# A change to a kernel

A Trainium2 kernel in raw Bass for eight cores. Each change is traced through the code before it is run; then its result is given, and at the end why.

## The inputs

From the reference program:

~~~python
D_MODEL = 2048
BATCH = 1
SEQ = 512
DEPTH = 1
GRID_W = 64
CTX_LEN = 256
MIX_WIDTH = D_MODEL
HG_WIDTH = MIX_WIDTH // 2
DA_WIDTH = MIX_WIDTH - HG_WIDTH
HG_EXPAND = 128
HG_HEADS = HG_WIDTH // HG_EXPAND
HG_CHUNK = 64
DA_HEAD_DIM = 64
DA_V_DIM = 2 * DA_HEAD_DIM
DA_HEADS = DA_WIDTH // DA_V_DIM
Q_BLOCK = 128
ROPE_BASE = 10000.0
PEER_HEADS = 8
PEER_NKEYS = 128
PEER_EXPERTS = PEER_NKEYS * PEER_NKEYS
PEER_QDIM = 256
PEER_TOPK = 16
PEER_BLOCK = 128
RMS_EPS = 1e-6
IN_WIDTHS = (HG_WIDTH,) * 5 + (DA_WIDTH,) * 3
IN_COLS = sum(IN_WIDTHS)
IN_SPLITS = tuple(int(s) for s in np.cumsum(IN_WIDTHS)[:-1])
kernel_name = 'hybrid_hgrn2_diffattn_peer_block'
F32 = jnp.float32
_drawn_inputs = setup_inputs
def setup_inputs(seed: int = 0) -> dict:
    key = jax.random.key(seed)
    ks = jax.random.split(key, 22)
    L = DEPTH
    def nrm(k, shape, s):
        return jax.random.normal(k, shape, jnp.float32) * s
    return {
        'x': nrm(ks[0], (BATCH, SEQ, D_MODEL), 1.0),
        'c': nrm(ks[1], (BATCH, D_MODEL), 1.0),
        'ctx': nrm(ks[2], (BATCH, CTX_LEN, D_MODEL), 1.0),
        'c_ctx': nrm(ks[3], (D_MODEL,), 1.0),
        'w_ada': nrm(ks[4], (L, D_MODEL, 6 * D_MODEL), 0.5 * D_MODEL ** -0.5),
        'b_ada': nrm(ks[5], (L, 6 * D_MODEL), 0.01),
        'norm1_g': 1.0 + nrm(ks[6], (L, D_MODEL), 0.1),
        'w_in': nrm(ks[7], (L, D_MODEL, IN_COLS), D_MODEL ** -0.5),
        'hg_gamma': nrm(ks[8], (L + 1, 2, HG_WIDTH), 0.5),
        'hg_norm_g': 1.0 + nrm(ks[9], (L, HG_WIDTH), 0.1),
        'da_lambda_q1': nrm(ks[10], (L, DA_HEAD_DIM), 0.1),
        'da_lambda_k1': nrm(ks[11], (L, DA_HEAD_DIM), 0.1),
        'da_lambda_q2': nrm(ks[12], (L, DA_HEAD_DIM), 0.1),
        'da_lambda_k2': nrm(ks[13], (L, DA_HEAD_DIM), 0.1),
        'da_subln_g': 1.0 + nrm(ks[14], (L, DA_WIDTH), 0.1),
        'w_out': nrm(ks[15], (L, MIX_WIDTH, D_MODEL), MIX_WIDTH ** -0.5),
        'norm2_g': 1.0 + nrm(ks[16], (L, D_MODEL), 0.1),
        'peer_w_query': nrm(ks[17], (L, D_MODEL, PEER_HEADS * PEER_QDIM), D_MODEL ** -0.5),
        'peer_sub_keys': nrm(ks[18], (L, PEER_HEADS, 2, PEER_NKEYS, PEER_QDIM // 2), (PEER_QDIM // 2) ** -0.5),
        'peer_u': nrm(ks[19], (L, PEER_EXPERTS, D_MODEL), D_MODEL ** -0.5),
        'peer_v': nrm(ks[20], (L, PEER_EXPERTS, D_MODEL), 0.5),
        'final_norm_g': 1.0 + nrm(ks[21], (D_MODEL,), 0.1),
    }
def setup_inputs(seed=0):
    import zlib
    import numpy as np
    out = dict(_drawn_inputs(seed))
    spreads = {}
    factors = {'b_ada': 3.645,
     'hg_gamma': 6.391,
     'hg_norm_g': 3.222,
     'da_lambda_q1': 8.0,
     'da_lambda_q2': 3.856,
     'da_subln_g': 2.776}
    for name, (base, spread) in spreads.items():
        noise = np.random.default_rng([zlib.crc32(name.encode()), seed]).standard_normal(out[name].shape)
        drawn = base * np.exp(spread * noise) if base else spread * noise
        out[name] = __import__('jax').numpy.asarray(drawn.astype(out[name].dtype))
    for name, factor in factors.items():
        out[name] = (out[name] * factor).astype(out[name].dtype)
    return out
~~~

## The kernel

This version passes the check below. Parts that the changes do not touch are left out, as marked.

~~~python
import math
from contextlib import ExitStack
import numpy as np
import concourse.bass as bass
from concourse import mybir
F32 = mybir.dt.float32
F32R = mybir.dt.float32r
U8 = mybir.dt.uint8
U32 = mybir.dt.uint32
ALU = mybir.AluOpType
ACT = mybir.ActivationFunctionType
AX = mybir.AxisListType
CORES = 8
P = 128
D = 2048
KT = D // P
SEQ = 512
CTX = 256
TOK = SEQ + CTX
# ... lines 20 to 24 left out
HEADS = 8
# ... lines 26 to 31 left out
WIDE = 1024
LEVELS = 6
LAM_INIT = 0.8 - 0.6 * math.exp(0.0)
TOPK = 16
NKEYS = 128
EXPERTS = NKEYS * NKEYS
HALF_HEADS = HEADS // 2
PICKS = HALF_HEADS * TOPK
RING = 12
# ... lines 41 to 54 stand in the diff
    return HALVES.index((n, j))
def done_with(n):
    return half_of(n, 1) + 1
def load_half(sp, k, dram, m):
    if m >= len(HALVES):
        return
    if m >= RAWS:
        sp.wait_ge(k.z["used"], m - RAWS + 1)
    n, j = HALVES[m]
    sp.dma_start(k.raw[m % RAWS][:], dram["w_head"][n, :, j * HALF:(j + 1) * HALF]).then_inc(k.raw_in[m % RAWS], 16)
def split_high(nc, act, k, m):
    if m >= len(HALVES):
        return
    act.wait_ge(k.raw_in[m % RAWS], 16 * (m // RAWS) + 16)
    if m >= HIGHS:
        act.wait_ge(k.z["used"], m - HIGHS + 1)
    nc.scalar.activation(k.hi[m % HIGHS][:], k.raw[m % RAWS][:], ACT.Copy).then_inc(k.z["hi"], 1)
def split_low(nc, dve, k, m):
    if m >= len(HALVES):
        return
    dve.wait_ge(k.z["hi"], m + 1)
    nc.vector.tensor_tensor(k.lo[m % RAWS][:], k.raw[m % RAWS][:], k.hi[m % HIGHS][:].bitcast(F32), ALU.subtract).then_inc(k.z["lo"], 1)
# ... lines 77 to 88 stand in the diff
    else:
        tok = lambda h, kt: h[:, kt, 0:SEQ]
        dst = lat
    for kt in kts:
        w = slice(kt % 8 * P, (kt % 8 + 1) * P)
        if ready is not None:
            pe.wait_ge(ready, 2 * kt + 2)
        mm(dst, hi[:, w], tok(k.h_hi, kt), start=kt == 0, stop=False)
# ... lines 97 to 109 stand in the diff
    def __init__(self, first, groups, pattern):
        assert sum(pattern) == KT
        self.first, self.groups, self.pattern = first, groups, pattern
    def at(self, b):
        j, s = divmod(b, len(self.pattern))
        if b < 0 or j >= self.groups:
            return range(0)
        before = KT * j + sum(self.pattern[:s])
        return range(before, before + self.pattern[s])
# ... lines 119 to 125 stand in the diff
            if j:
                sp.wait_ge(z["acc"], 17 * j)
            sp.dma_start(bias[:], dram["b_ada2"][:, (self.first + j) * WIDE:(self.first + j + 1) * WIDE]).then_inc(bias_in, 16)
        if i >= len(st):
            sp.wait_ge(z["acc"], 17 * ((i - len(st)) // KT) + (i - len(st)) % KT + 1)
        sp.dma_start(st[i % len(st)][:], dram["w_ada2"][self.first + j, kt]).then_inc(st_in[i % len(st)], 16)
    def product(self, nc, dve, k, z, st, st_in, acc, bias, bias_in, i):
        v = nc.vector
        j, kt = divmod(i, KT)
        dve.wait_ge(st_in[i % len(st)], 16 * (i // len(st)) + 16)
        w, c = st[i % len(st)], k.c_act[:, kt, 0:1]
        if kt == 0:
            if j:
                dve.wait_ge(z["mod_sum"], 2 * j)
            v.tensor_scalar(acc[:], w[:], c, None, ALU.mult).then_inc(z["acc"], 1)
        else:
            dve.wait_ge(z["acc"], 17 * j + kt)
            v.scalar_tensor_tensor(acc[:], w[:], c, acc[:], ALU.mult, ALU.add).then_inc(z["acc"], 1)
        if kt == KT - 1:
            dve.wait_ge(z["acc"], 17 * j + KT)
            dve.wait_ge(bias_in, 16 * j + 16)
            v.tensor_tensor(acc[0:1, :], acc[0:1, :], bias[:], ALU.add).then_inc(z["acc"], 1)
    def store(self, nc, act, dram, z, bank, read, mrow, j, half):
        done = 2 * j + half
        act.wait_ge(z["mod_sum"], done + 1)
        if done:
            act.wait_ge(z["mod_stored"], 16 * done)
        nc.scalar.activation(mrow[:], bank[0:1, :], ACT.Copy).then_inc(read, 1)
WIDE_GATES = Wide(0, 6, (2, 2, 2, 2, 2, 2, 2, 2, 0, 0))
MOD1_CHUNKS = ADA1 // 4
STAGES = 6
LIGHT_STAGES = 2
def load_light(sp, k, dram, l):
# ... lines 159 to 165 stand in the diff
        sem = lambda n: k.semaphore(nc, n, passing=True)
        kz = k.z
# ... lines 168 to 180 left out
        S = k.S
# ... lines 182 to 189 left out
        def _(sp):
# ... lines 191 to 196 left out
            for i in range(4 * MOD1_CHUNKS):
# ... lines 198 to 201 left out
                    for dst, name in ((b_ada, "b_ada"), (g1, "norm1_g"), (k.ident, "ident"), (strip_sum, "strip_sum")):
                        sp.dma_start(dst[:], dram[name]).then_inc(z["small_too"], 16)
# ... lines 204 to 212 stand in the diff
                sp.dma_start(k.floor[d][:], dram[name].to_broadcast([P, NEAR])).then_inc(k.floor_in, 16)
            for l in range(LIGHT_STAGES):
                load_light(sp, k, dram, l)
            for i in range(len(k.st)):
                WIDE_GATES.load(sp, dram, None, k.st, k.st_in, k.bias, k.bias_in, i)
# ... lines 218 to 223 left out
        def _(act):
# ... lines 225 to 252 left out
            for m in range(3):
                split_high(nc, act, k, m)
            copy_row(0)
            for q in range(4):
# ... lines 257 to 267 stand in the diff
        @block.vector
        def _(dve):
# ... lines 270 to 302 left out
            def low(t):
                dve.wait_ge(z["h_hi"], 2 * t + 2)
                for j, (lo, hi) in enumerate(KINDS):
                    v.scalar_tensor_tensor(k.h_lo[:, t, lo:hi], x(t, lo, hi), mod[:, shift_of(t), j:j + 1], k.h_hi[:, t, lo:hi].bitcast(F32),
                                           ALU.add, ALU.subtract).then_inc(z["h_lo"], 1)
            for t in range(KT):
                add_squares(t)
            for m in range(3):
                split_low(nc, dve, k, m)
            for q in range(4):
# ... lines 313 to 324 stand in the diff
            pe.wait_ge(z["c_wide"], 1)
            def sum_squares():
                pe.wait_ge(z["ones"], 3)
                pe.wait_ge(z["sqd"], KT)
                mm(ss_ctx, k.ones[:], sums[:, SEQ:TOK], start=True, stop=True)
                mm(ss_lat, k.ones[:], sums[:, 0:SEQ], start=True, stop=True).then_inc(z["ss"], 1)
# ... lines 331 to 345 left out
            def step(q, u):
                quarter_of_unit(nc, pe, k, u, q, ready=z["h_lo"])
            sum_squares()
            for n in range(4 * MOD1_CHUNKS):
                mod_unit(n)
                if n % 4 == 0 and n:
                    turn_row(n // 4 - 1)
                if n in STEPS_AT:
# ... lines 354 to 369 stand in the diff
    with ExitStack() as ctx:
        sb = lambda n, s, d=F32: ctx.enter_context(nc.sbuf_tensor(n, s, d))
        sem = lambda n: k.semaphore(nc, n, passing=True)
        kz, wide = k.z, WIDE_GATES
# ... lines 374 to 376 left out
        whole, turned = sb("whole_tokens", [P, TOK]), sb("turned_tokens", [P, TOK])
        own = sb("h_own", [P, KT, OWN])
        row, sig, raw_part = sb("own_rows", [P, 512]), sb("part_sigmoid", [P, 4 * OWN]), sb("part_raw", [P, 4 * OWN])
        dup = sb("twice_identity1", [P, OWN])
        acc, mrow = sb("mod2_acc", [P, WIDE]), sb("mod2_row", [1, 512])
# ... lines 382 to 387 left out
        lev, diag = sb("levels", [P, LEVELS, 2, OWN]), sb("diag_key", [P, 1, OWN])
        masks, prod = sb("level_masks", [OWN, LEVELS + 1, OWN]), sb("masked", [OWN, (LEVELS + 1) * OWN])
        share = sb("recurrence_weights", [P, SHARE])
# ... lines 391 to 397 stand in the diff
        IN = ((OWN, OWN + NEAR), (OWN + NEAR, OWN + NEAR + P), (OWN + NEAR + P, MINT))
        CONSTS = 16 * 2
        turned_before = lambda *event: TURNED.index(event)
        @block.sync
        def _(sp):
            def load_wide(b):
                for i in wide.at(b):
                    if i >= len(st):
                        wide.load(sp, dram, z, st, s_a, bias, k.bias_in, i)
            def store_share(h):
                sp.wait_ge(z["col"], h + 1)
# ... lines 409 to 419 stand in the diff
                    if l + LIGHT_STAGES < 8 * QUERY_GROUPS:
# ... lines 421 to 423 left out
                    store_share(b // 8 - 1)
# ... lines 425 to 430 stand in the diff
            g = nc.gpsimd
            g.tensor_tensor(own[:], k.h_hi[:, :, 0:OWN].bitcast(F32), k.h_lo[:, :, 0:OWN].bitcast(F32), ALU.add).then_inc(z["own"], 1)
            g.memset(kd[MIN][:, 0:OWN], 0.0)
            g.memset(kd[MAJ][:, 0:OWN + 1], 0.0)
            g.memset(cum_o[:, :, :, 0:1], 0.0).then_inc(z["zero"], 1)
# ... lines 436 to 439 left out
            def keys(h):
# ... lines 441 to 448 left out
            def decayed(h):
                pool.wait_ge(z["key"], h + 1)
                for n, (d, width) in enumerate(((MAJ, TOK), (MIN, MINT))):
                    pool.wait_ge(z["kx"], 2 * h + n + 1)
                    g.tensor_tensor(kd[d][:, OWN:width], kd[d][:, OWN:width], f[d][:, OWN:width], ALU.mult).then_inc(z["kd"], 1)
            def exponents(h):
# ... lines 455 to 460 stand in the diff
                    o = lev[:, l]
# ... lines 462 to 477 left out
        @block.scalar
# ... lines 479 to 485 stand in the diff
                a(k.keep[:, 0:SEQ], k.kb[0], ACT.Copy).then_inc(kz["kb_read"], 1)
            def take_min(h):
                act.wait_ge(kz["used"], done_with(2 * h + 1))
                if h:
                    act.wait_ge(z["kd"], 2 * h)
                a(f_min[:], k.kb[1], ACT.Sigmoid).then_inc(kz["kb_read"], 1)
# ... lines 492 to 516 left out
            def keep_far(h):
                act.wait_ge(z["far"], h + 1)
# ... lines 519 to 527 stand in the diff
                act.dma_start(dram["ht"][t], turned[:]).then_inc(z["turned_out"], 16)
            def level_decays(h):
                act.wait_ge(z["x"], h + 1)
                a(lev[:], lev[:], ACT.Exp).then_inc(z["ex"], 1)
# ... lines 532 to 536 left out
            def folded(g):
# ... lines 538 to 541 left out
                else:
# ... lines 543 to 545 left out
                    a(raw_part[:], part, ACT.Copy).then_inc(z["t_read"], 1)
            def mod2_row(j, half):
                wide.store(nc, act, dram, z, T, z["t_read"], mrow, j, half)
# ... lines 549 to 565 stand in the diff
                    keep_turned(TURNS_AT[b])
# ... lines 567 to 579 left out
        def _(dve):
# ... lines 581 to 638 left out
            def active_part(g):
# ... lines 640 to 652 stand in the diff
                    scans(h)
# ... lines 654 to 665 left out
        def _(pe):
            mm = nc.tensor.matmul
            def light_unit(l):
# ... lines 669 to 674 stand in the diff
                    kt, side = 2 * (l % 8) + t, slice(t * OWN, (t + 1) * OWN)
                    last = mm(M[side, :], own[:, kt], light[l % LIGHT_STAGES][:, t * 512:(t + 1) * 512], start=kt < 2, stop=kt >= KT - 2)
# ... lines 677 to 699 left out
            def levels(h):
# ... lines 701 to 704 left out
                for l in range(LEVELS + 1):
                    x, y = (diag[:, 0], query[:, h]) if l == 0 else (lev[:, l - 1, 0], lev[:, l - 1, 1])
                    last = mm(V[0:OWN, l * OWN:(l + 1) * OWN], x, y, start=True, stop=True)
                last.then_inc(z["lv"], 1)
            def turn_tokens(b):
                t, h = TURNS_AT[b], b // 8
# ... lines 711 to 724 stand in the diff
                    turn_tokens(b)
# ... lines 726 to 741 left out
def low_turned(nc, dve, k, kt):
    dve.wait_ge(k.zt["t_hi"], kt + 1)
    nc.vector.tensor_tensor(k.ht[:, kt, 1], k.ht_raw[:, kt, 1], k.ht[:, kt, 0].bitcast(F32), ALU.subtract).then_inc(k.zt["t_lo"], 1)
def high_shares(nc, act, k, s, t):
    shares = k.share_raw[:].rearrange("p h (t n) -> p h t n", n=OWN)
    nc.scalar.activation(k.share_hi[s][:, :, t], shares[:, :, t], ACT.Copy).then_inc(k.zt["s_hi"], 1)
def low_shares(nc, dve, k, s, t):
# ... lines 749 to 768 stand in the diff
        rot, rtmp, qblk, ex = sb("rope_key", [P, SEQ]), sb("rope_tmp", [P, SEQ]), sb("query_blocks", [P, HEADS, P]), sb("exp", [P, TOK])
        nmx, nb, sums, rinv = (sb(n, [P, HEADS]) for n in ("neg_max", "exp_bias", "exp_sums", "exp_inv"))
        pt, own = sb("attention_weights", [P, SHARE]), sb("h_own_b", [P, KT, OWN])
        st, acc, bias, mrow = [sb(f"ada2_{s}b", [P, WIDE]) for s in range(3)], sb("mod2_acc_b", [P, WIDE]), sb("mod2_bias_b", [1, WIDE]), sb("mod2_row_b", [1, 512])
        qa, dan, S, R, T, M = k.da_query, k.da_gain, k.S, k.R, k.T, k.M
        lights = st + [k.raw[s] for s in SPARE]
        qcos = rot
# ... lines 776 to 787 stand in the diff
                for i in wide.at(b):
                    wide.load(sp, dram, z, st, s_a, bias, z["bias_in"], i)
            def load_gate_light(l):
                if l >= len(lights):
                    sp.wait_ge(z["l_used"], l - len(lights) + 1)
                sp.dma_start(lights[l % len(lights)][:], dram["w_light"][QUERY_GROUPS + l // 8, :, l % 8 * LIGHT:(l % 8 + 1) * LIGHT]).then_inc(s_l[l % len(lights)], 16)
            for dst, src in ((perm, dram["rope_perm"]), (cos, dram["rope_cos"]), (sin, dram["rope_sin"]), (dup, dram["twice_identity"][:, 0:OWN])):
# ... lines 795 to 809 stand in the diff
                if b == KEY_STEPS - 4:
                    for l in range(len(lights), len(lights) + len(st)):
                        load_gate_light(l)
                if b == KEY_STEPS - 3:
                    sp.wait_ge(kz["used"], len(HALVES) - 2)
# ... lines 815 to 825 left out
            sp.wait_ge(z["pt_out"], 16 * HEADS)
            sp.wait_ge(z["mod_stored"], 16 * 2 * wide.groups)
        @block.gpsimd
        def _(pool):
            g = nc.gpsimd
            g.memset(qblk[:], 0.0).then_inc(z["zero"], 1)
# ... lines 832 to 838 stand in the diff
                    pool.wait_ge(z["qblk"], 1)
                g.tensor_tensor(rot[:], key[h % KEYS][:, 0:SEQ], cos[:], ALU.mult).then_inc(z["cos"], 1)
                pool.wait_ge(z["rtmp"], h + 1)
                pool.wait_ge(z["cos"], h + 1)
                g.tensor_tensor(rot[:], rot[:], rtmp[:], ALU.add).then_inc(z["kr"], 1)
                if h == 2:
                    g.tensor_tensor(own[:], k.h_hi[:, :, 0:OWN].bitcast(F32), k.h_lo[:, :, 0:OWN].bitcast(F32), ALU.add).then_inc(z["own"], 1)
        @block.scalar
        def _(act):
            a = nc.scalar.activation
            def take_key(h):
                n = 2 * HEADS + h
                act.wait_ge(kz["used"], done_with(n))
                if h >= KEYS:
# ... lines 853 to 859 stand in the diff
                if h:
                    act.wait_ge(z["pt"], h)
                a(ex[:], S[:, 0:TOK], ACT.Exp, bias=nb[:, h:h + 1], scale=0.125, accum_out=sums[:, h:h + 1]).then_inc(z["e"], 1)
            def keep_weights(h):
                act.wait_ge(z["pt"], h + 1)
# ... lines 865 to 869 left out
            def gate_rows(g):
                act.wait_ge(z["l_used"], 8 * g + 8)
                a(k.gate_rows[:, g], M[:], ACT.Copy).then_inc(z["m_read"], 1)
            def mod2_row(j, half):
                wide.store(nc, act, dram, z, M, z["m_read"], mrow, j, half)
                act.wait_ge(z["m_read"], 2 * j + half + 1)
# ... lines 876 to 884 stand in the diff
                    act.wait_ge(z["lam"], 1)
                    a(lame[:], lams[:], ACT.Exp).then_inc(z["lam"], 1)
                if q == 3 and n < HEAD_UNITS:
                    take_key(n - 2 * HEADS)
                if b == KEY_STEPS:
                    act.wait_ge(z["at_in"], 16 * HEADS)
# ... lines 891 to 904 left out
        def _(dve):
# ... lines 906 to 912 left out
                v.tensor_tensor(rtmp[:], R[:], sin[:], ALU.mult).then_inc(z["rtmp"], 1)
# ... lines 914 to 916 left out
                v.tensor_reduce(nmx[:, col], S[:, 0:TOK], AX.X, ALU.max, negate=True).then_inc(z["mx"], 1)
                dve.wait_ge(z["mx"], h + 1)
                v.tensor_scalar(nb[:, col], nmx[:, col], 0.125, None, ALU.mult).then_inc(z["nb"], 1)
# ... lines 920 to 927 left out
            def prepare():
                dve.wait_ge(z["rotq"], 1)
                v.tensor_tensor(heads_of(rtmp), heads_of(R), own_places(sin), ALU.mult).then_inc(z["qtmp"], 1)
# ... lines 931 to 934 left out
                v.tensor_tensor(qblk[OWN:P, :, OWN:P], heads_of(qcos)[OWN:P], heads_of(rtmp)[OWN:P], ALU.add).then_inc(z["qblk"], 1)
                dve.wait_ge(z["lam_in"], 32)
                v.tensor_tensor(lamp[:], lamv[:, 0:2], lamv[:, 2:4], ALU.mult).then_inc(z["ready"], 1)
                dve.wait_ge(z["ready"], 1)
                v.tensor_reduce(lams[:], lamp[:], AX.X, ALU.add).then_inc(z["lam"], 1)
                dve.wait_ge(z["lam"], 2)
                v.tensor_tensor(neglam[:], lame[:, 1:2], lame[:, 0:1], ALU.subtract).then_inc(z["lam"], 1)
                dve.wait_ge(z["lam"], 3)
                v.tensor_scalar(neglam[:], neglam[:], -LAM_INIT, None, ALU.add).then_inc(z["lam"], 1)
                v.tensor_scalar(dan[:], dan[:], 1.0 - LAM_INIT, None, ALU.mult).then_inc(z["lam"], 1)
                dve.wait_ge(z["lam"], 5)
                v.tensor_copy(comb[0:OWN], dup[0:OWN])
# ... lines 947 to 953 stand in the diff
                    prepare()
                if b - 1 in ROTATED_AT:
                    maxima(ROTATED_AT[b - 1])
                    weights(ROTATED_AT[b - 1])
# ... lines 958 to 966 left out
        @block.tensor
# ... lines 968 to 974 stand in the diff
                    pe.wait_ge(z["qtmp"], 1)
                mm(R[:], perm[:], key[h % KEYS][:, 0:SEQ], start=True, stop=True).then_inc(z["rot"], 1)
            def scores(h):
                pe.wait_ge(z["kr"], h + 1)
# ... lines 979 to 982 left out
            def turned(h):
# ... lines 984 to 993 left out
            def gate_light(l):
                pe.wait_ge(s_l[l % len(lights)], 16 * (l // len(lights)) + 16)
                if l == 0:
                    pe.wait_ge(z["own"], 1)
                if l % 8 == 0:
                    pe.wait_ge(z["m_read"], 2 * wide.groups + l // 8)
                for t in range(2):
                    kt, side = 2 * (l % 8) + t, slice(t * OWN, (t + 1) * OWN)
# ... lines 1002 to 1008 stand in the diff
                    pe.wait_ge(z["const_in"], CONSTS)
                    mm(R[:], perm[:], flat(qa), start=True, stop=True).then_inc(z["rotq"], 1)
                if b - 2 in ROTATED_AT:
                    turned(ROTATED_AT[b - 2])
# ... lines 1013 to 1025 left out
TURNED_OFFSET = 2 * 4 * HEADS * SHARE
def weighted_sums(nc, k, dram):
    with ExitStack() as ctx:
        sb = lambda n, s, d=F32: ctx.enter_context(nc.sbuf_tensor(n, s, d))
        sem = lambda n: k.semaphore(nc, n)
        ht, mix = k.ht, k.mix
        for n, part in (("high", k.share_hi), ("low", k.share_lo)):
            part.append(sb(f"{n}_attention", [P, HEADS, TT, OWN], F32R))
        hi, lo = k.share_hi, k.share_lo
# ... lines 1035 to 1042 left out
        acc = k.psum_a[:, 1024:2048]
        R, U, E, W = (k.psum_b[:, s * 512:(s + 1) * 512] for s in range(4))
# ... lines 1045 to 1084 left out
        def _(act):
# ... lines 1086 to 1091 left out
            def mod2_row(j, half):
                wide.store(nc, act, dram, z, W, z["w_read"], mrow, j, half)
                act.wait_ge(z["w_read"], 2 * j + half + 1)
                lo = (wide.first + j) * WIDE + half * 512
# ... lines 1096 to 1147 left out
        def _(pe):
            mm = nc.tensor.matmul
            def weighted(i):
# ... lines 1151 to 1155 left out
                for t in range(TT):
                    if kt == 0:
                        pe.wait_ge(zt["s_lo"], TT * s + t + 1)
                    turned = [ht[:, kt, j, t * P:(t + 1) * P] for j in range(2)]
# ... lines 1160 to 1212 left out
def ring_unit(n):
    G = D // 512
# ... lines 1215 to 1220 left out
def output_and_experts(nc, k, dram):
    with ExitStack() as ctx:
        sb = lambda n, s, d=F32: ctx.enter_context(nc.sbuf_tensor(n, s, d))
        sem = lambda n: k.semaphore(nc, n)
        HJ = 2 * HALF_HEADS
        G = D // 512
# ... lines 1227 to 1229 left out
        FIRST = PICKS - 12
        ss, ssum, rstd = sb("ss2", [P, 4]), sb("ss2_sum", [P, 1]), sb("rstd2", [P, 1])
        keys, qt = sb("sub_keys", [P, HJ, 2 * NKEYS]), sb("query_turned", [P, G, 2, 2, OWN])
# ... lines 1233 to 1246 left out
        A, B = k.psum_a, k.psum_b
# ... lines 1248 to 1264 left out
        earlier = lambda n: [m for m in range(n) if row_place(m) == row_place(n)]
# ... lines 1266 to 1268 left out
        used = z["used"]
# ... lines 1270 to 1308 left out
        def _(act):
# ... lines 1310 to 1329 left out
            for half in range(2):
                act.wait_ge(z["ht"], half + 1)
                tiles = slice(8 * half, 8 * half + 8)
                turned = B[:, half * 512:(half + 1) * 512].rearrange("p (t n) -> p t n", n=OWN)
# ... lines 1334 to 1418 left out
        def _(dve):
# ... lines 1420 to 1523 left out
            for pick in range(PICKS):
                gathered(PICKS + pick)
                row, acc, w = ring[row_place(PICKS + pick)], y[pick % 2 if pick < FIRST else 1], weight[:, pick:pick + 1]
# ... lines 1527 to 1548 left out
class Shared:
# ... lines 1550 to 1552 left out
    def semaphore(self, nc, name, passing=False):
# ... lines 1554 to 1560 left out
def program(nc, dram):
    with ExitStack() as ctx:
        k = Shared(nc)
        sb = lambda n, s, d=F32, c=ctx: c.enter_context(nc.sbuf_tensor(n, s, d))
# ... lines 1565 to 1569 left out
        with ExitStack() as c1:
            pb = lambda n, banks: c1.enter_context(nc.psum_tensor(n, [P, 512 * banks], F32))
            k.token_place = nc.sbuf_base
            k.h_hi = sb("h_hi", [P, KT, TOK], F32R, c1)
            h_lo_place = nc.sbuf_base
            k.h_lo = sb("h_lo", [P, KT, TOK], F32R, c1)
            k.x = nc.alloc_sbuf_tensor_at("x_all", [P, KT, TOK], F32, offset=h_lo_place)
            raw_place = nc.sbuf_base
            k.raw, k.raw_in = [sb(f"unit_raw{s}", [P, HALF], F32, c1) for s in range(RAWS)], [k.semaphore(nc, f"unit_in{s}", passing=True) for s in range(RAWS)]
            k.lo = [nc.alloc_sbuf_tensor_at(f"unit_low{s}", [P, HALF], F32R, offset=raw_place + s * HALF * 4) for s in range(RAWS)]
            k.hi = [sb(f"unit_high{s}", [P, HALF], F32R, c1) for s in range(HIGHS)]
# ... lines 1581 to 1586 stand in the diff
            k.light_used, k.bias_in, k.floor_in = (k.semaphore(nc, n, passing=True) for n in ("light_used", "ada2_bias_in", "floor_in"))
# ... lines 1588 to 1590 left out
            at = lambda n, shape, offset: nc.alloc_sbuf_tensor_at(n, shape, F32, offset=k.stage_place + 4 * offset)
# ... lines 1592 to 1599 left out
            at = lambda n, shape, d, offset: nc.alloc_sbuf_tensor_at(n, shape, d, offset=k.token_place + offset)
# ... lines 1601 to 1608 left out
        turned = sb("weights_and_turned", [P, TURNED_OFFSET // 4 + KT * 2 * TOK])
# ... lines 1610 to 1612 left out
        k.psum_a, k.psum_b = (ctx.enter_context(nc.psum_tensor(f"p_{n}", [P, 2048], F32)) for n in ("rows", "turned"))
# ... lines 1614 to 1629 left out
def token_order(core):
    reverse = core >= CORES // 2
    own = CORES - 1 - core if reverse else core
    chunks = [own] + [c for c in range(CORES) if c != own]
    lat = np.concatenate([np.arange(c * OWN, (c + 1) * OWN) for c in chunks])
# ... lines 1635 to 1641 left out
def rope_tables(tok):
    feat = np.arange(P)
    n_freq = 16
    inv = 10000.0 ** (-np.arange(n_freq, dtype=np.float32) / n_freq)
# ... lines 1646 to 1657 left out
def layout(inputs):
# ... lines 1659 to 1680 left out
    keys = np.asarray(inputs["peer_sub_keys"][0]).reshape(2, HALF_HEADS, 2, NKEYS, P)
# ... lines 1682 to 1701 left out
    for core in range(CORES):
        lat, cx, own, reverse = token_order(core)
# ... lines 1704 to 1707 left out
        m["floor_min"], m["floor_maj"] = floors(own)
        cores.append(m)
    return cores
def build_program(arrays):
# ... lines 1712 to 1718 stand in the diff
def kernel(**inputs):
    from concourse.bass_utils import run_bass_kernel_spmd
    cores = [{f"in_{name}": v for name, v in m.items()} for m in layout(inputs)]
    nc = build_program({name: (v.shape, v.dtype) for name, v in cores[0].items()})
    r = run_bass_kernel_spmd(nc, cores, core_ids=list(range(CORES)))
    y = np.empty((SEQ, D), np.float32)
    for core in range(CORES):
        y[token_order(core)[0][:OWN]] = np.asarray(r.results[core]["y_own"])
    return y.reshape(1, SEQ, D)
~~~

## The check

Each version is built for the chip and then run in the instruction-level simulator with its race detector on. The run must end, and the outputs must be finite and agree with the reference within bounds. A version can fail by a data race, a semaphore race, a deadlock, NaN or inf, wrong values, a read of memory that it has not written, or a refusal by the build. The simulator fills memory that was never written with NaN and refuses most reads of bytes that still belong to an earlier tile. The race detector takes semaphore waits and drains, with what follows from them, as order. Queue order serves between TensorE's matmuls and transposes, except in the row-tile case below; on another engine it does not order a compute instruction's write after an earlier compute instruction's read, whatever the distance. It also counts as data races, when nothing orders them, two engines on one PSUM bank and 32-partition quadrant, reads included; two matmuls from different row tiles of one tiling mode into one bank and quadrant; and two Pool instructions in which different Q7 cores both read or both write the same 16 partitions, the cores being counted from each operand's start partition. A wait on an engine's compute instruction covers its earlier compute instructions. Most reads of SBUF or PSUM bytes last written under another tensor's name are refused, padding included.

## Change 1, to the kernel above

~~~diff
--- before.py
+++ after.py
@@ -41,14 +41,17 @@
 MIN, MAJ = 0, 1
 SHARE = TT * OWN
 HEAD_UNITS = 3 * HEADS
-OPENING_UNITS = 2
-GATE_UNITS = 18
+AHEAD = (2 * HEADS, 2 * HEADS + 1)
+OPENING = [0, 1]
+GATE_ORDER = list(range(2, 2 * HEADS)) + [2 * HEADS + 2, 2 * HEADS + 3]
+KEY_FIRST = 2 * HEADS + 4
+IN_BANKS = OPENING + GATE_ORDER + list(range(KEY_FIRST, HEAD_UNITS))
 RAWS = 5
 def kind_of(n):
     return ("maj", "min")[n % 2] if n < 2 * HEADS else "key"
 def with_context(n):
-    return sum(kind_of(m) != "min" for m in range(n))
-HALVES = [(n, j) for j in range(2) for n in range(OPENING_UNITS)] + [(n, j) for n in range(OPENING_UNITS, HEAD_UNITS) for j in range(2)]
+    return sum(kind_of(m) != "min" for m in IN_BANKS[:IN_BANKS.index(n)])
+HALVES = [(n, j) for j in range(2) for n in OPENING + list(AHEAD)] + [(n, j) for n in IN_BANKS[len(OPENING):] for j in range(2)]
 HALF = UNIT // 2
 HIGHS = 3
 def half_of(n, j):
@@ -77,12 +80,15 @@
 def quarter_of_unit(nc, pe, k, n, q, ready=None):
     mm = nc.tensor.matmul
     m = half_of(n, q // 2)
-    hi, lo, lat, ctx = k.hi[m % HIGHS], k.lo[m % RAWS], k.kb[n % 2], k.kc[:, 0:CTX]
+    hi, lo = k.hi[m % HIGHS], k.lo[m % RAWS]
+    ahead, place = n in AHEAD, 0 if n in AHEAD else IN_BANKS.index(n)
+    lat, ctx = (k.ahead_lat[n % 2], k.ahead_ctx[n % 2]) if ahead else (k.kb[n % 2], k.kc[:, 0:CTX])
+    opens = n != AHEAD[1]
     kts = range(4 * q, 4 * q + 4)
     if q % 2 == 0:
         pe.wait_ge(k.z["lo"], m + 1)
-    if q == 0 and n >= 2:
-        pe.wait_ge(k.z["kb_read"], n - 1)
+    if q == 0 and place >= 2:
+        pe.wait_ge(k.z["kb_read"], place - 1)
     if kind_of(n) == "min":
         tok = lambda h, kt: h[:, kt, :].rearrange("p (a n) -> p a n", a=3)[:, 0:3:2, :]
         dst = lat.rearrange("p (a n) -> p a n", a=2)
@@ -97,13 +103,13 @@
         mm(dst, hi[:, w], tok(k.h_lo, kt), start=False, stop=False)
         last = mm(dst, lo[:, w], tok(k.h_hi, kt), start=False, stop=kt == KT - 1)
     if kind_of(n) != "min":
-        if q == 0 and with_context(n):
+        if q == 0 and not ahead and with_context(n):
             pe.wait_ge(k.z["kc_read"], with_context(n))
         for kt in kts:
             w = slice(kt % 8 * P, (kt % 8 + 1) * P)
-            mm(ctx, hi[:, w], k.h_hi[:, kt, SEQ:TOK], start=kt == 0, stop=False)
-            mm(ctx, hi[:, w], k.h_lo[:, kt, SEQ:TOK], start=False, stop=False)
-            last = mm(ctx, lo[:, w], k.h_hi[:, kt, SEQ:TOK], start=False, stop=kt == KT - 1)
+            mm(ctx, hi[:, w], k.h_hi[:, kt, SEQ:TOK], start=opens and kt == 0, stop=False, skip_group_check=ahead)
+            mm(ctx, hi[:, w], k.h_lo[:, kt, SEQ:TOK], start=False, stop=False, skip_group_check=ahead)
+            last = mm(ctx, lo[:, w], k.h_hi[:, kt, SEQ:TOK], start=False, stop=kt == KT - 1, skip_group_check=ahead)
     if q % 2:
         last.then_inc(k.z["used"], 1)
 class Wide:
@@ -119,7 +125,7 @@
     def summed_at(self, b):
         j, s = divmod(b, len(self.pattern))
         half = s - (len(self.pattern) - 2)
-        return [(j, half)] if j < self.groups and half >= 0 else []
+        return [(j, half)] if 0 <= j < self.groups and half >= 0 else []
     def load(self, sp, dram, z, st, st_in, bias, bias_in, i):
         j, kt = divmod(i, KT)
         if kt == 0:
@@ -159,7 +165,7 @@
     if l >= LIGHT_STAGES:
         sp.wait_ge(k.light_used, l - LIGHT_STAGES + 1)
     sp.dma_start(k.light[l % LIGHT_STAGES][:], dram["w_light"][l // 8, :, l % 8 * LIGHT:(l % 8 + 1) * LIGHT]).then_inc(k.light_in[l % LIGHT_STAGES], 16)
-STEPS_AT = {13: (0, 0), 14: (0, 1), 21: (1, 0), 22: (1, 1), 29: (2, 1)}
+STEPS_AT = {11: (0, 0), 13: (0, 1), 19: (1, 0), 21: (1, 1), 23: (0, AHEAD[0]), 25: (1, AHEAD[0]), 27: (0, AHEAD[1]), 29: (2, 1)}
 def opening(nc, k, dram):
     with ExitStack() as ctx:
         sb = lambda n, s, d=F32: ctx.enter_context(nc.sbuf_tensor(n, s, d))
@@ -204,9 +210,9 @@
                 if i in (3, 4):
                     load_half(sp, k, dram, 2 * (i - 3))
                     load_half(sp, k, dram, 2 * (i - 3) + 1)
-                if i == 24:
-                    load_half(sp, k, dram, 4)
-            for m in range(5, 7):
+                if i in (20, 25):
+                    load_half(sp, k, dram, 4 + i // 25)
+            for m in range(6, 8):
                 load_half(sp, k, dram, m)
             sp.wait_ge(z["mod_used"], 30)
             for d, name in ((MIN, "floor_min"), (MAJ, "floor_maj")):
@@ -257,11 +263,15 @@
                 copy_row(2 * q + 1)
                 for t in range(4):
                     shifted(4 * q + t)
+                if q == 2:
+                    split_high(nc, act, k, 4)
                 if q < 3:
                     copy_row(2 * q + 2)
+                if q == 1:
+                    split_high(nc, act, k, 3)
                 if q == 2:
-                    split_high(nc, act, k, 3)
-            split_high(nc, act, k, 4)
+                    split_high(nc, act, k, 5)
+            split_high(nc, act, k, 6)
             act.wait_ge(kz["used"], done_with(0))
             a(k.keep[:, SEQ:TOK], k.kc[:, 0:CTX], ACT.Copy).then_inc(kz["kc_read"], 1)
             a(k.keep[:, 0:SEQ], k.kb[0], ACT.Copy).then_inc(kz["kb_read"], 1)
@@ -313,12 +323,14 @@
                 modulation(2 * q)
                 for t in range(4):
                     scaled(4 * q + t)
+                if q == 3:
+                    split_low(nc, dve, k, 5)
                 modulation(2 * q + 1)
                 for t in range(4):
                     low(4 * q + t)
-                if q == 2:
-                    split_low(nc, dve, k, 3)
-            split_low(nc, dve, k, 4)
+                if q in (1, 2):
+                    split_low(nc, dve, k, q + 2)
+            split_low(nc, dve, k, 6)
         @block.tensor
         def _(pe):
             mm = nc.tensor.matmul
@@ -354,16 +366,22 @@
                     step(*STEPS_AT[n])
             turn_row(MOD1_CHUNKS - 1)
             step(2, 0)
+            step(1, AHEAD[1])
             step(3, 0)
             step(3, 1)
 EARLY_WIDTH = 3 * UNIT + WIDE + 2 * NEAR
-GATE_STEPS = 4 * (GATE_UNITS - OPENING_UNITS)
+GATE_STEPS = 4 * len(GATE_ORDER)
+FIRST_STEP = -4
+def gate_step(b):
+    return (AHEAD[(b - FIRST_STEP) // 2], 2 + b % 2) if b < 0 else (GATE_ORDER[b // 4], b % 4)
+def head_step(b):
+    return (0, 0) if b == FIRST_STEP else (0, None) if b <= 0 else divmod(b, 8)
 QUERY_GROUPS = 4
 LIGHTS_AT = [2] * 4 + [1, 0] * (8 * (QUERY_GROUPS - 1))
 LIGHTS_AT += [0] * (GATE_STEPS - len(LIGHTS_AT))
 TURNS_AT = {8 * (t // 3) + 1 + 2 * (t % 3): t for t in range(KT)}
 def lights_at(b):
-    return range(sum(LIGHTS_AT[:b]), sum(LIGHTS_AT[:b + 1])) if b < GATE_STEPS else range(0)
+    return range(sum(LIGHTS_AT[:b]), sum(LIGHTS_AT[:b + 1])) if 0 <= b < GATE_STEPS else range(0)
 FOLD_AT = {b + 1: l // 8 for b in range(GATE_STEPS) for l in lights_at(b) if l % 8 == 7}
 TURNED = [event for b in range(GATE_STEPS) for event in [("fold", FOLD_AT.get(b))] * (b in FOLD_AT) + [("sum",) + s for s in WIDE_GATES.summed_at(b)]]
 def gates_and_weights(nc, k, dram):
@@ -391,7 +409,7 @@
         M, T, F, S = k.M, k.T, k.R, k.S
         V = S[:, 0:(LEVELS + 1) * OWN]
         names = ("const_in whole turn turned turned_out own row fold t_read silu sig f1 f2 lf zero near cum eb kx qx qi key kd x ex diag ab far far_read lv pr col "
-                 "acc mod_sum mod_row mod_stored share_out")
+                 "acc mod_sum mod_row mod_stored share_out ahead key_out")
         z = {n: sem("p2_" + n) for n in names.split()}
         s_l, s_a = k.light_in, k.st_in
         block = ctx.enter_context(nc.Block())
@@ -409,11 +427,12 @@
                 sp.dma_start(dram["at"][h], share[:]).then_inc(z["share_out"], 16)
             for dst, src in ((dup, dram["twice_identity"][:, 0:OWN]), (masks, dram["level_masks"])):
                 sp.dma_start(dst[:], src).then_inc(z["const_in"], 16)
-            load_half(sp, k, dram, half_of(OPENING_UNITS, 0) + 3)
+            for m in range(8, 10):
+                load_half(sp, k, dram, m)
             load_wide(0)
             load_wide(1)
-            for b in range(GATE_STEPS):
-                n, q = OPENING_UNITS + b // 4, b % 4
+            for b in range(FIRST_STEP, GATE_STEPS):
+                n, q = gate_step(b)
                 if q % 2 == 0:
                     load_half(sp, k, dram, half_of(n, q // 2) + 4)
                 for l in lights_at(b):
@@ -425,6 +444,7 @@
             store_share(HEADS - 1)
             sp.wait_ge(z["share_out"], 16 * HEADS)
             sp.wait_ge(z["turned_out"], 16 * KT)
+            sp.wait_ge(z["key_out"], 16 * len(AHEAD))
             sp.wait_ge(z["mod_stored"], 16 * 2 * wide.groups)
         @block.gpsimd
         def _(pool):
@@ -455,6 +475,8 @@
                 pool.wait_ge(z["cum"], h + 1)
                 if h:
                     pool.wait_ge(z["lv"], h)
+                else:
+                    pool.wait_ge(z["key_out"], 16 * len(AHEAD))
                 cums = [cum_o[:, d] for d in range(2)]
                 for l in range(LEVELS):
                     L = OWN >> (l + 1)
@@ -479,7 +501,7 @@
         def _(act):
             a = nc.scalar.activation
             def take_maj(h):
-                n = 2 * h
+                n = 2 * h if h < HEADS else GATE_ORDER[2 * h - 2]
                 act.wait_ge(kz["used"], done_with(n))
                 act.wait_ge(z["kd"], 2 * h)
                 a(k.keep[:, SEQ:TOK], k.kc[:, 0:CTX], ACT.Copy).then_inc(kz["kc_read"], 1)
@@ -519,9 +541,18 @@
                 if h:
                     act.wait_ge(z["share_out"], 16 * h)
                 a(share[:], F[:, 0:SHARE], ACT.Copy).then_inc(z["far_read"], 1)
+            def take_ahead(j):
+                act.wait_ge(kz["used"], done_with(AHEAD[j]))
+                to = (turned[:], lev[:].rearrange("p l d n -> p (l d n)"))[j]
+                a(to[:, SEQ:TOK], k.ahead_ctx[j], ACT.Copy)
+                a(to[:, 0:SEQ], k.ahead_lat[j], ACT.Copy).then_inc(z["ahead"], 1)
+                act.wait_ge(z["ahead"], j + 1)
+                act.dma_start(dram["keys"][j], to).then_inc(z["key_out"], 16)
             def keep_turned(t):
                 act.wait_ge(z["turn"], t + 1)
-                if t:
+                if t == 0:
+                    act.wait_ge(z["key_out"], 16 * len(AHEAD))
+                else:
                     act.wait_ge(z["turned_out"], 16 * t)
                 a(turned[:], S[:, 0:TOK], ACT.Copy).then_inc(z["turned"], 1)
                 act.wait_ge(z["turned"], t + 1)
@@ -549,17 +580,19 @@
                 act.wait_ge(z["t_read"], turned_before("sum", j, half) + 1)
                 lo = (wide.first + j) * WIDE + half * 512
                 act.dma_start(dram["mod2"][:, lo:lo + 512], mrow[:]).then_inc(z["mod_stored"], 16)
-            for b in range(GATE_STEPS):
-                h, o = divmod(b, 8)
-                n, q = OPENING_UNITS + b // 4, b % 4
+            for b in range(FIRST_STEP, GATE_STEPS):
+                h, o = head_step(b)
+                n, q = gate_step(b)
                 if o == 0:
                     take_min(h)
-                if b == 0:
-                    split_high(nc, act, k, half_of(n, 0) + 1)
+                if b == FIRST_STEP:
+                    split_high(nc, act, k, half_of(n, 1) + 1)
                 if q % 2 == 0:
                     split_high(nc, act, k, half_of(n, q // 2) + 2)
                 if o == 0:
                     logs(h)
+                if b in (-2, 0):
+                    take_ahead((b + 2) // 2)
                 if o == 1:
                     decays(h)
                 if b in TURNS_AT:
@@ -640,13 +673,13 @@
                 dve.wait_ge(z["t_read"], turned_before("fold", g) + 1)
                 v.tensor_tensor(query[:, 4 * g:4 * g + 4].rearrange("p h n -> p (h n)"), raw_part[:], sig[:], ALU.mult).then_inc(z["silu"], 1)
             dve.wait_ge(k.floor_in, 32)
-            for b in range(GATE_STEPS):
-                h, o = divmod(b, 8)
-                n, q = OPENING_UNITS + b // 4, b % 4
+            for b in range(FIRST_STEP, GATE_STEPS):
+                h, o = head_step(b)
+                n, q = gate_step(b)
                 if o == 0:
                     floors(h)
-                if b == 0:
-                    split_low(nc, dve, k, half_of(n, 0) + 1)
+                if b == FIRST_STEP:
+                    split_low(nc, dve, k, half_of(n, 1) + 1)
                 if q % 2 == 0:
                     split_low(nc, dve, k, half_of(n, q // 2) + 2)
                 if o == 1:
@@ -669,6 +702,7 @@
                 pe.wait_ge(s_l[l % LIGHT_STAGES], 16 * (l // LIGHT_STAGES) + 16)
                 if l == 0:
                     pe.wait_ge(z["own"], 1)
+                    pe.wait_ge(z["ahead"], len(AHEAD))
                 elif l % 8 == 0:
                     pe.wait_ge(z["row"], l // 8)
                 for t in range(2):
@@ -711,14 +745,16 @@
                 pe.wait_ge(z["whole"], t + 1)
                 if t:
                     pe.wait_ge(z["turned"], t)
+                else:
+                    pe.wait_ge(z["ahead"], len(AHEAD))
                 if h:
                     pe.wait_ge(z["col"], h)
                 for n in range(TT):
                     last = nc.tensor.transpose(S[:, n * P:(n + 1) * P], whole[:, n * P:(n + 1) * P], k.ident[:])
                 last.then_inc(z["turn"], 1)
-            for b in range(GATE_STEPS):
-                h, o = divmod(b, 8)
-                quarter_of_unit(nc, pe, k, OPENING_UNITS + b // 4, b % 4)
+            for b in range(FIRST_STEP, GATE_STEPS):
+                h, o = head_step(b)
+                quarter_of_unit(nc, pe, k, *gate_step(b))
                 for l in lights_at(b):
                     light_unit(l)
                 if b in TURNS_AT:
@@ -749,20 +785,21 @@
     shares = k.share_raw[:].rearrange("p h (t n) -> p h t n", n=OWN)
     dve.wait_ge(k.zt["s_hi"], TT * s + t + 1)
     nc.vector.tensor_tensor(k.share_lo[s][:, :, t], shares[:, :, t], k.share_hi[s][:, :, t].bitcast(F32), ALU.subtract).then_inc(k.zt["s_lo"], 1)
-KEY_STEPS = 4 * (HEAD_UNITS - GATE_UNITS)
+KEY_STEPS = 4 * (HEAD_UNITS - KEY_FIRST)
 KEYS = 4
-ROTATED_AT = {3: 0, 5: 1, 7: 2, 10: 3, 13: 4, 17: 5, 21: 6, 24: 7}
+ROTATED_AT = {2: 0, 4: 1, 6: 2, 8: 3, 10: 4, 12: 5, 14: 6, 16: 7}
 GATE_GROUPS = 2
 GATE_LIGHTS = 8 * GATE_GROUPS
-GATE_LIGHTS_AT = {16: (0,), 17: (1,), 18: (2,), 22: (3,), 23: (4, 5), 24: (6, 7, 8), 25: range(9, 13), 26: range(13, GATE_LIGHTS)}
+GATE_LIGHTS_AT = {12: (0,), 13: (1,), 14: (2,), 15: (3,), 16: (4, 5, 6), 17: range(7, 12), 18: range(12, GATE_LIGHTS)}
 SPARE = (3, 4, 0)
-WIDE_KEYS = Wide(WIDE_GATES.groups, 1, (2, 2, 2) + (1,) * 10 + (0, 0))
+WIDE_KEYS = Wide(WIDE_GATES.groups, 1, (3, 2, 2, 2, 2) + (1,) * 5 + (0, 0))
 def keys_and_weights(nc, k, dram):
     with ExitStack() as ctx:
         sb = lambda n, s, d=F32: ctx.enter_context(nc.sbuf_tensor(n, s, d))
         sem = lambda n: k.semaphore(nc, n, passing=True)
         kz, wide = k.z, WIDE_KEYS
-        key = [k.keep] + [sb(f"da_key{s}", [P, TOK]) for s in range(1, KEYS)]
+        key = [sb(f"da_key{s}", [P, TOK]) for s in range(KEYS - 1)]
+        key.insert(len(AHEAD), k.keep)
         perm, cos, sin, dup = sb("rope_perm", [P, P]), sb("rope_cos", [P, SEQ]), sb("rope_sin", [P, SEQ]), sb("twice_identity2", [P, OWN])
         lamv, lamp, lams, lame, neglam = (sb(n, s) for n, s in (("lam_vectors", [P, 4, 64]), ("lam_prod", [P, 2, 64]), ("lam_sums", [P, 2]), ("lam_exp", [P, 2]), ("neg_lam", [P, 1])))
         comb, weigh = sb("softmax_weights", [P, OWN]), sb("weigh", [P, OWN])
@@ -776,12 +813,17 @@
         flat = lambda t: t[:].rearrange("p a n -> p (a n)")
         heads_of = lambda t: t[:].rearrange("p (h n) -> p h n", n=OWN)
         own_places = lambda t: t[:, 0:OWN].rearrange("p (o n) -> p o n", o=1).to_broadcast([P, HEADS, OWN])
-        names = ("const_in lam_in lam ready zero rotq qcos qtmp qblk key_out cos rot rtmp kr s mx nb e inv w pt ptr pt_out acc mod_sum m_read mod_stored bias_in at_in own l_used")
+        names = ("const_in lam_in lam ready zero rotq qcos qtmp qblk key_out cos rot rtmp kr s mx nb e inv w pt ptr pt_out acc mod_sum m_read mod_stored bias_in at_in key_in own l_used")
         z = {n: sem("p3_" + n) for n in names.split()}
         s_a, s_l = ([sem(f"p3_{n}{s}") for s in range(w)] for n, w in (("ada2_in", len(st)), ("light_in", len(lights))))
         block = ctx.enter_context(nc.Block())
         CONSTS = 16 * 4
         STEPS = max(ROTATED_AT) + 3
+        def key_ready(eng, h):
+            if h < len(AHEAD):
+                eng.wait_ge(z["key_in"], 16 * len(AHEAD))
+            else:
+                eng.wait_ge(z["key_out"], h - len(AHEAD) + 1)
         @block.sync
         def _(sp):
             def load_wide(b):
@@ -795,15 +837,17 @@
                 sp.dma_start(dst[:], src).then_inc(z["const_in"], 16)
             sp.dma_start(lamv[:], dram["da_lambda"].to_broadcast([P, 4, 64])).then_inc(z["lam_in"], 16)
             sp.dma_start(dan[:], dram["da_subln_g"]).then_inc(z["lam_in"], 16)
+            for j in range(len(AHEAD)):
+                sp.dma_start(key[j][:], dram["keys"][j]).then_inc(z["key_in"], 16)
             load_wide(0)
             for h in range(HEADS):
                 sp.dma_start(k.share_raw[:, h], dram["at"][h]).then_inc(z["at_in"], 16)
             for b in range(KEY_STEPS):
-                n, q = GATE_UNITS + b // 4, b % 4
+                n, q = KEY_FIRST + b // 4, b % 4
                 if q % 2 == 0:
                     load_half(sp, k, dram, half_of(n, q // 2) + 4)
                 load_wide(b + 1)
-                if b == 15:
+                if b == 11:
                     sp.wait_ge(z["acc"], 17 * wide.groups)
                     for l in range(len(st)):
                         load_gate_light(l)
@@ -832,7 +876,7 @@
             pool.wait_ge(z["const_in"], CONSTS)
             g.tensor_tensor(heads_of(qcos), qa[:], own_places(cos), ALU.mult).then_inc(z["qcos"], 1)
             for h in range(HEADS):
-                pool.wait_ge(z["key_out"], h + 1)
+                key_ready(pool, h)
                 if h:
                     pool.wait_ge(z["s"], h)
                 else:
@@ -853,7 +897,7 @@
                     act.wait_ge(z["s"], h - KEYS + 1)
                 a(key[h % KEYS][:, SEQ:TOK], k.kc[:, 0:CTX], ACT.Copy).then_inc(kz["kc_read"], 1)
                 a(key[h % KEYS][:, 0:SEQ], k.kb[n % 2], ACT.Copy).then_inc(kz["kb_read"], 1)
-                act.wait_ge(kz["kb_read"], n + 1)
+                act.wait_ge(kz["kb_read"], IN_BANKS.index(n) + 1)
                 act.sem_inc(z["key_out"], 1)
             def exponentials(h):
                 act.wait_ge(z["nb"], h + 1)
@@ -876,9 +920,9 @@
                 lo = (wide.first + j) * WIDE + half * 512
                 act.dma_start(dram["mod2"][:, lo:lo + 512], mrow[:]).then_inc(z["mod_stored"], 16)
             act.sem_inc(z["key_out"], 1)
-            take_key(1)
+            take_key(len(AHEAD) + 1)
             for b in range(STEPS):
-                n, q = GATE_UNITS + b // 4, b % 4
+                n, q = KEY_FIRST + b // 4, b % 4
                 if q % 2 == 0 and n < HEAD_UNITS:
                     split_high(nc, act, k, half_of(n, q // 2) + 2)
                 if b == 0:
@@ -947,7 +991,7 @@
                 v.tensor_scalar(comb[OWN:P], dup[OWN:P], neglam[OWN:P], None, ALU.mult).then_inc(z["ready"], 1)
                 dve.wait_ge(z["ready"], 2)
             for b in range(STEPS):
-                n, q = GATE_UNITS + b // 4, b % 4
+                n, q = KEY_FIRST + b // 4, b % 4
                 if q % 2 == 0 and n < HEAD_UNITS:
                     split_low(nc, dve, k, half_of(n, q // 2) + 2)
                 if b == 1:
@@ -968,7 +1012,7 @@
         def _(pe):
             mm = nc.tensor.matmul
             def rotated(h):
-                pe.wait_ge(z["key_out"], h + 1)
+                key_ready(pe, h)
                 if h:
                     pe.wait_ge(z["rtmp"], h)
                 else:
@@ -1002,7 +1046,7 @@
                     last = mm(M[side, :], own[:, kt], lights[l % len(lights)][:, t * 512:(t + 1) * 512], start=kt < 2, stop=kt >= KT - 2)
                 last.then_inc(z["l_used"], 1)
             for b in range(STEPS):
-                n, q = GATE_UNITS + b // 4, b % 4
+                n, q = KEY_FIRST + b // 4, b % 4
                 if n < HEAD_UNITS:
                     quarter_of_unit(nc, pe, k, n, q)
                 if b == 1:
@@ -1581,6 +1625,7 @@
             kb, k.kc, k.S = pb("p_unit", 2), pb("p_unit_context", 1), pb("p_scores", 2)
             k.kb = [kb[:, s * 512:(s + 1) * 512] for s in range(2)]
             k.R, k.T, k.M = pb("p_r", 1), pb("p_t", 1), pb("p_m", 1)
+            k.ahead_lat, k.ahead_ctx = (k.S[:, 0:SEQ], k.M[:]), [k.S[:, SEQ + j * CTX:SEQ + (j + 1) * CTX] for j in range(2)]
             k.z = {n: k.semaphore(nc, "unit_" + n, passing=True) for n in ("hi", "lo", "used", "kb_read", "kc_read")}
             k.keep = sb("kept_head", [P, TOK], F32, c1)
             k.light_in, k.st_in = [k.semaphore(nc, f"light_in{s}", passing=True) for s in range(LIGHT_STAGES)], [k.semaphore(nc, f"ada2_in{s}", passing=True) for s in range(4)]
@@ -1712,7 +1757,7 @@
     nc = bass.Bass("TRN2", target_bir_lowering=False)
     dram = {name[3:]: nc.dram_tensor(name, shape, mybir.dt.from_np(dtype), kind="ExternalInput").ap() for name, (shape, dtype) in arrays.items()}
     dram["y"] = nc.dram_tensor("y_own", (OWN, D), F32, kind="ExternalOutput").ap()
-    for name, shape in (("ht", (KT, P, TOK)), ("at", (HEADS, P, SHARE)), ("pt", (HEADS, P, SHARE)), ("mod2", (1, 4 * D))):
+    for name, shape in (("ht", (KT, P, TOK)), ("keys", (len(AHEAD), P, TOK)), ("at", (HEADS, P, SHARE)), ("pt", (HEADS, P, SHARE)), ("mod2", (1, 4 * D))):
         dram[name] = nc.dram_tensor("kept_" + name, shape, F32, kind="Internal").ap()
     program(nc, dram)
     return nc
~~~

### Trace

1. The diff in order.
   - Constants: `AHEAD`=(16,17), `GATE_ORDER`=2..15,18,19, `KEY_FIRST`=20, `IN_BANKS`, `with_context`, `HALVES`.
   - `quarter_of_unit`: units 16 and 17 write `ahead_lat`/`ahead_ctx`. `opens` removes a start flag, and the `kb_read`/`kc_read` waits use the place in `IN_BANKS`.
   - `summed_at` and `lights_at` guard negative steps.
   - Opening: new `STEPS_AT`, the loads of halves, the split places on ACT and DVE, and four steps after the last row.
   - Second phase: steps from -4, `gate_step`, `head_step`, semaphores `ahead` and `key_out`, `take_ahead`, and waits on Pool (levels), ACT (`keep_turned`) and PE (lights, turns).
   - Third phase: 16 key steps, schedules, `key` slots, `key_in`, `key_ready`.
   - Program: PSUM views of `k.S` and `k.M`, and DRAM `keys`.

2. Halves. The list is 0:(0,0), 1:(1,0), 2:(16,0), 3:(17,0), 4:(0,1), 5:(1,1), 6:(16,1), 7:(17,1), 8:(2,0), 9:(2,1), ..., 36:(18,0), ..., 47:(23,1). Does `used` count up in that order? On PE the odd quarters are (1,0) at n=19, (1,1) at 21, (1,16) at 25, (1,17) after the loop, then (3,0) and (3,1). These are halves 0,1,2,3,4,5, so `used` goes 1..6. The second phase gives 16's quarter 3 =7, 17's =8, then units 2 onward. The order matches.

3. Opening, possible deadlock.
   - Loads: half 4 at i=20 goes to a fresh slot. Half 5 at i=25 waits `used`>=1, met at n=19. Half 6 waits 2 and half 7 waits 3 (n=25).
   - ACT: `split_high(3)` waits `used`>=1 (n=19), 4 waits 2 (n=21), 5 waits 3 (n=25), 6 waits 4 (half 3, after the loop).
   - PE at n=29 runs `(2, 1)`, which needs `lo`>=6, from `split_low(5)` after `scaled(12..15)`. That needs modulation(6), whose row is turned at n=28. `split_high(5)` stands before `copy_row(7)`, which waits for later units. So no cycle shows in the printed lines.
   - `h_lo` for tiles 8..11 comes after row 5, turned at n=24, which is before 29.

4. Are `k.S` and `k.M` free in the opening? `S = k.S` stands there, but its uses, and `mod_unit`/`turn_row`, are left out. This place is not settled by the printed lines.

5. Accumulation in the shared bank. `k.ahead_ctx` is `k.S[:, SEQ + j * CTX:...]`, so columns 512..767 and 768..1023. Both lie in the second bank of `p_scores`, 512 fp32 wide. Unit 16 starts at kt=0 (n=23) and clears the bank's bits. Unit 17 (n=27) has `opens` false, so start=False, and lands on clear bits: it overwrites, then adds. This is the first of the Trainium skill's PSUM idioms: one `first_mm` for the bank, the groups on disjoint columns. Among the printed writes the sums are right.

6. Second phase, PE: b=-4 is (16,2), -3 is (16,3), -2 is (17,2), -1 is (17,3), 0 is (2,0). Waits:
   - b=-4: `lo`>=7, met in the opening.
   - b=-2: `lo`>=8, from `split_low(7)` at DVE's b=-4, which needs `hi`>=8 from ACT's b=-4.
   - b=0: `lo`>=9, and `kb_read`>=1 for unit 2.

   ACT splits 7 and 8 at b=-4 (`used`>=5, 6), 9 at b=-2 (`used`>=7), and 10 at b=0 (`used`>=8). Loads: 8, 9, then 10 at -4 (`used`>=6), 11 at -2 (`used`>=7), 12 at 0. No cycle.

7. Bank sharing between engines. `if b in (-2, 0): take_ahead((b + 2) // 2)` runs `take_ahead(0)` on ACT at b=-2. Its waits are `act.wait_ge(kz["used"], done_with(AHEAD[j]))` = `used`>=7, that is, PE past (16,3). It then executes `a(to[:, SEQ:TOK], k.ahead_ctx[j], ACT.Copy)`, a read of S columns 512..767.

   What does PE do after `used` reaches 7? It runs (17,2) and (17,3): 12 latent matmuls into `k.M` and 12 context matmuls into S columns 768..1023 for each quarter. That is the same 2 KiB bank and all four quadrants.

   Does any wait hold PE until ACT has read? In `quarter_of_unit(17, 2)`:
   - `pe.wait_ge(k.z["lo"], m + 1)` asks for 8. DVE gives that after ACT's `split_high(7)`, two steps before `take_ahead(0)`.
   - The `kb_read` wait needs q=0.
   - The `kc_read` wait is excluded by `not ahead`.
   - `ready` is None.
   - (17,3) has an odd q, so it waits for nothing.
   - `lights_at` is empty for negative b, and no turn falls there. The PE lines after `turn_tokens` are left out. From the printed ones, o is None at b=-3..-1.
   - PE's waits on `z["ahead"]` are all later: `light_unit(0)` and turn 0, both in b>=0.

   In the other direction ACT waits `used`>=7, not 8, so its read does not follow unit 17's writes either. Neither access is ordered before the other.

8. Would overlap really occur? ACT's `split_high(9)` is released at the same `used`>=7, and the context copy follows it. Meanwhile PE is in the 48 matmuls of unit 17's second half. The columns are disjoint, but the Trainium skill's PSUM page says to guard by bank × quadrant, not by address. A PE write against a ScalarE read on one bank and quadrant raises `PSUM_COLLISION` there, disjoint columns included. The check counts the pair as a data race.

9. The rest of `take_ahead`. The read of S columns 0..511 at j=0 is in the other bank, which PE leaves alone until turn 0, and that waits `ahead`>=2. `take_ahead(1)` at b=0 waits `used`>=8. Its reads of M and S's second bank meet no PE write before `ahead`>=2: light 0 and turn 0 both wait. The two context and latent copies are followed by a wait on `ahead` before the DMA, and a wait on the later copy covers the earlier. `turned` is next written after `key_out`>=32, and so is Pool's `lev` for h=0. `lev` flattened is 6·2·64=768=TOK, so the shape fits.

10. Third phase, in brief. `key[2]` is `k.keep`: `take_maj(8)` takes GATE_ORDER[14]=18, head 2. `take_key(3)` takes unit 19, with `kb_read` 18 = IN_BANKS.index(19)+1. Heads 0 and 1 come through DRAM `keys`, written after the second phase's wait `key_out`>=32 and read into `key[0]` and `key[1]` with both increments awaited (32). The `WIDE_KEYS` pattern 3+8+5 sums to 16. Unit 23 ends at b=15 and is rotated at 16. No printed line contradicts this.

11. Weighing. No deadlock shows in the printed waits, and the accumulation flags hold. The one definite fault is ACT's copy of `ahead_ctx[0]` while PE still accumulates `ahead_ctx[1]` in the same bank, with no wait either way. It is met early in the second phase, on every schedule as far as ordering goes. The forecast is a data race by PSUM bank conflict.

Verdict before the run: it fails with a data race (chance of passing: 6 in 100).

### Result

The version failed with a data race.

~~~text
PsumBankConflict: PSUM bank conflict (core 0): Activation READ(p_scores) and the earlier PE WRITE(p_scores) both use PSUM bank 4, partitions 0-31, and nothing orders them: the earlier instruction is PE instruction #470 and engine Activation is only synchronized with PE instructions through #450.
Prior Instruction I-3101 :  PE Matmult out=[dt.float32@p_scores_set+768:[[1024, 128], [1, 256]]] in=[dt.float32r@h_lo_set+8192:[[12288, 128], [1, 256]], dt.float32r@unit_high1_set+256:[[1024, 128], [1, 128]]] start_tensor_calc=False stop_tensor_calc=False tile_size=(128, 128) tile_position=(0, 0) 
Current Instruction I-1752 : ACT Activation out=[dt.float32@turned_tokens_set+512:[[768, 128], [1, 256]]] in=[dt.float32@p_scores_set+512:[[1024, 128], [1, 256]], 0, 1, 0] func=ActivationFunctionType.Copy 
~~~

## Trying a fix

Step 7 found it: Activation's read at `p_scores` 512 is `ahead_ctx[0]` in `take_ahead(0)`. PE instruction #470, writing at 768, is unit 17's half 7 (`unit_high1`, kt 10) in `ahead_ctx[1]`, same bank 4. Both takes must wait for unit 17.

~~~diff
--- before.py
+++ after.py
@@ -543,5 +543,5 @@
                 a(share[:], F[:, 0:SHARE], ACT.Copy).then_inc(z["far_read"], 1)
             def take_ahead(j):
-                act.wait_ge(kz["used"], done_with(AHEAD[j]))
+                act.wait_ge(kz["used"], done_with(AHEAD[-1]))
                 to = (turned[:], lev[:].rearrange("p l d n -> p (l d n)"))[j]
                 a(to[:, SEQ:TOK], k.ahead_ctx[j], ACT.Copy)
~~~

Both takes now wait for `used` >= 8, so every context write of unit 17 comes first, and light 0 and turn 0 already wait for `ahead` >= 2. PE needs only `lo` >= 8 to reach that count, supplied at the step -4 splits, so no cycle arises. The main risk is a hidden fault in left-out lines that now see negative steps, such as the condition before `store_share`, or in the third phase's shortened schedule. Chance of passing: 77 in 100.

The patched version passed the check.

The run confirms that ordering ACT's copy after unit 17 cures the fault in the check; the patched version was not run on a chip. "Both takes must wait for unit 17" is too strong: `take_ahead(1)` already did, and take 0's latent copy, in the other bank, needs no such wait. That copy's overlap with (17,2) and (17,3) is given up. The forecast's risk in left-out lines was a guess. No other printed place needs mending.

## Why change 1 failed

The deciding rule comes from the task's check and the Trainium skill's PSUM page: two engines on one bank and quadrant need order, disjoint columns included.

On a chip, that page measures a TensorE write against a ScalarE read as `PSUM_COLLISION` with wrong data read. Whether the two overlap in time here was not measured.

Before change 1 no unit ran ahead: latent and context results lay in separate banks, and `kb_read` and `kc_read` held PE before it rewrote them.

The trace in hindsight. Step 7 decided it, and step 8 named the bank-and-quadrant rule. Step 10's wording slips in one place: the second phase's wait `key_out`>=32 passes once DRAM `keys` are written, so it is the third phase's read that comes after it, not the writing. The counts in steps 6 to 8 that decide the case hold: 12 latent and 12 context matmuls per quarter, 48 for the half, `lo`>=8, and `used`>=8 for unit 17. Step 4 was left open because the opening's uses of `k.S` are not printed; the patched version's pass settles it for the check. The same pass settles the deadlock question of steps 3 and 6, and the third-phase hand-over that step 10 treated briefly. Step 7 could rely on printed lines only, those after `turn_tokens` being left out; the message shows that no order came from there.

To carry over. When two accumulators are packed into one PSUM bank on the same quadrants, check that the evacuation of the first waits for the last matmul into the bank, not only for the last matmul of its own columns, or that PE waits for that evacuation before it writes the second's columns.
